# A change to a kernel

A Trainium2 kernel in Tile. Each change is traced through the code before it is run; then its result is given, and at the end why.

## The inputs

From the reference program:

~~~python
D_MODEL = 1024
BATCH = 1
SEQ = 512
DEPTH = 2
GLA_HEADS = 4
GLA_DK = D_MODEL // 2 // GLA_HEADS
GLA_DV = D_MODEL // GLA_HEADS
GLA_GATE_RANK = 16
GLA_TAU = 16.0
GLA_CHUNK = 64
NSA_HEADS = 16
NSA_GROUPS = 4
NSA_HPG = NSA_HEADS // NSA_GROUPS
NSA_HEAD_DIM = D_MODEL // NSA_HEADS
CMP_BLOCK = 32
CMP_STRIDE = 16
CMP_HIDDEN = 256
SLC_BLOCK = 64
SLC_TOP_N = 16
WINDOW = 512
Q_BLOCK = 128
ROPE_THETA = 500000.0
ROT_DIM = NSA_HEAD_DIM // 4
N_EXPERTS = 16
N_EXPERT_GROUPS = 4
EXPERTS_PER_GROUP = N_EXPERTS // N_EXPERT_GROUPS
TOP_K = 2
D_FF_EXPERT = D_MODEL // 4
DN_ALPHA = (2 * DEPTH) ** 0.25
DN_BETA = (8 * DEPTH) ** -0.25
LN_EPS = 1e-5
NEG = -1e30
BIG = 1e30
N_GLA_LAYERS = (DEPTH + 1) // 2
N_NSA_LAYERS = DEPTH // 2
GLA_IN = 2 * GLA_HEADS * GLA_DK + 2 * GLA_HEADS * GLA_DV + GLA_GATE_RANK
NSA_IN = NSA_HEADS * NSA_HEAD_DIM + 6 * NSA_GROUPS * NSA_HEAD_DIM + 3 * NSA_HEADS
kernel_name = 'hybrid_gla_nsa_moe_deepnorm'
_drawn_inputs = setup_inputs
def setup_inputs(seed: int = 0) -> dict:
    key = jax.random.key(seed)
    ks = jax.random.split(key, 20)
    f32 = jnp.float32
    def nrm(k, shape, scale):
        return jax.random.normal(k, shape, f32) * scale
    D = D_MODEL
    nG, nN = N_GLA_LAYERS, N_NSA_LAYERS
    cmp_in = CMP_BLOCK * NSA_HEAD_DIM
    return {
        'x': nrm(ks[0], (BATCH, SEQ, D), 1.0),
        'gla_w_in': nrm(ks[1], (nG, D, GLA_IN), D ** -0.5),
        'gla_w_gate_up': nrm(ks[2], (nG, GLA_GATE_RANK, GLA_HEADS * GLA_DK), GLA_GATE_RANK ** -0.5),
        'gla_b_gate': nrm(ks[3], (nG, GLA_HEADS * GLA_DK), 0.1),
        'gla_norm_g': 1.0 + nrm(ks[4], (nG, GLA_DV), 0.02),
        'gla_w_out': nrm(ks[5], (nG, GLA_HEADS * GLA_DV, D), DN_BETA * (GLA_HEADS * GLA_DV) ** -0.5),
        'nsa_w_in': nrm(ks[6], (nN, D, NSA_IN), D ** -0.5),
        'nsa_w_cmp_k1': nrm(ks[7], (nN, cmp_in, CMP_HIDDEN), cmp_in ** -0.5),
        'nsa_w_cmp_k2': nrm(ks[8], (nN, CMP_HIDDEN, NSA_HEAD_DIM), CMP_HIDDEN ** -0.5),
        'nsa_w_cmp_v1': nrm(ks[9], (nN, cmp_in, CMP_HIDDEN), cmp_in ** -0.5),
        'nsa_w_cmp_v2': nrm(ks[10], (nN, CMP_HIDDEN, NSA_HEAD_DIM), CMP_HIDDEN ** -0.5),
        'nsa_cmp_pe': nrm(ks[11], (nN, CMP_BLOCK, NSA_HEAD_DIM), 0.1),
        'nsa_w_out': nrm(ks[12], (nN, NSA_HEADS * NSA_HEAD_DIM, D), DN_BETA * (NSA_HEADS * NSA_HEAD_DIM) ** -0.5),
        'moe_w_router': nrm(ks[13], (D, N_EXPERTS), D ** -0.5),
        'moe_b_router': nrm(ks[14], (N_EXPERTS,), 0.01),
        'moe_w_gate': nrm(ks[15], (DEPTH, N_EXPERTS, D, D_FF_EXPERT), D ** -0.5),
        'moe_w_up': nrm(ks[16], (DEPTH, N_EXPERTS, D, D_FF_EXPERT), D ** -0.5),
        'moe_w_down': nrm(ks[17], (DEPTH, N_EXPERTS, D_FF_EXPERT, D), DN_BETA * D_FF_EXPERT ** -0.5),
        'ln_g': 1.0 + nrm(ks[18], (DEPTH, 2, D), 0.02),
        'ln_b': nrm(ks[19], (DEPTH, 2, D), 0.02),
    }
def setup_inputs(seed=0):
    import zlib
    import numpy as np
    out = dict(_drawn_inputs(seed))
    spreads = {}
    factors = {'gla_norm_g': 4.232, 'nsa_cmp_pe': 5.331}
    for name, (base, spread) in spreads.items():
        noise = np.random.default_rng([zlib.crc32(name.encode()), seed]).standard_normal(out[name].shape)
        drawn = base * np.exp(spread * noise) if base else spread * noise
        out[name] = __import__('jax').numpy.asarray(drawn.astype(out[name].dtype))
    for name, factor in factors.items():
        out[name] = (out[name] * factor).astype(out[name].dtype)
    return out
~~~

## The kernel

This version passes the check below. Parts that the changes do not touch are left out, as marked.

~~~python
import math
from contextlib import ExitStack, contextmanager
import concourse.bass as bass
import concourse.tile as tile
from concourse import mybir
from concourse._compat import with_exitstack
from concourse.masks import make_identity
F32 = mybir.dt.float32
F16 = mybir.dt.float16
BF16 = mybir.dt.bfloat16
I32 = mybir.dt.int32
U8 = mybir.dt.uint8
AF = mybir.ActivationFunctionType
OP = mybir.AluOpType
AX = mybir.AxisListType
P = 128
D = 1024
KT = 8
NT = 4
S = 512
WS = 64.0
IWS = 1.0 / WS
ALPHA = 4 ** 0.25
EPS = 1e-5
NE = 16
CAP = 96
# ... lines 27 to 33 stand in the diff
NHL = 4
HS = 16.0
NEG = -1e30
class Trunk:
    def __init__(self, ctx, tc, a, out):
        self.ctx, self.tc, self.nc, self.a, self.out = ctx, tc, tc.nc, a, out
        pool = lambda name, bufs, **kw: ctx.enter_context(tc.tile_pool(name=name, bufs=bufs, **kw))
        self.cst = pool("cst", 1)
        self.wp = pool("wp", 1)
        self.xp = pool("xp", 1)
        self.ps = pool("ps", 8, space=bass.MemoryType.PSUM)
        self.dr = pool("dr", 1, space=bass.MemoryType.DRAM)
        self.ph, self.big, self.na2 = None, None, 0
        self.wx, self.nwx, self.unit = None, 0, 0
        self.queue = []
        self.consts()
    @contextmanager
    def phase(self, name, na2=0):
        old = self.ph, self.big, self.na2
        with self.tc.tile_pool(name=name, bufs=1, reuse_waits="tile") as p:
            self.ph = p
            if na2:
                self.big, self.na2 = p, na2
            yield
        self.ph, self.big, self.na2 = old
    def later(self, *fns):
        self.queue.extend(fns)
    def pump(self, n=None):
        n = len(self.queue) if n is None else min(n, len(self.queue))
        for _ in range(n):
            self.queue.pop(0)()
    def drain(self):
        while self.queue:
            self.pump()
    def const(self, shape, dt, name):
        return self.cst.tile(shape, dt, name=name, tag=name)
    def bank(self, dt=F32):
        return self.ps.tile([P, 512] if dt == F32 else [P, 1024], dt, name="bank", tag="bank")
    def xtile(self, name):
        return self.xp.tile([P, D], F32, name=name, tag="x", bufs=5)
    def A2(self, name="A2"):
        return self.big.tile([P, D], F32, name=name, tag="A2", bufs=self.na2)
    def xt_tile(self, name="xt"):
        return self.xp.tile([P, 2, KT, P], F16, name=name, tag="T", bufs=5)
    def tmp(self, shape, dt, tag, bufs=2):
        return self.ph.tile(shape, dt, name=tag, tag=tag, bufs=bufs)
# ... lines 80 to 93 left out
    def bcast(self, name, row, n, pool=None, tag=None):
        t = (pool or self.cst).tile([P, n], F32, name=tag or name, tag=tag or name)
        self.nc.sync.dma_start(t, bass.AP(tensor=row.tensor, offset=row.offset, ap=[[0, P], [1, n]]))
        return t
    def ln_params(self, i):
        r = []
        for n in ("lng", "lnb"):
            row = self.a[n][i:i + 1]
            t = self.ph.tile([P, D], F32, name=n, tag="ln", bufs=2)
# ... lines 103 to 122 stand in the diff
        hl = self.const([P, 2, n], F16, name)
        nc.scalar.activation(hl[:, 0], src, AF.Copy, scale=scale)
        nc.vector.scalar_tensor_tensor(hl[:, 1], src, scale, hl[:, 0], op0=OP.mult, op1=OP.subtract)
        return hl
    def hilo(self, hi, lo, src):
        self.nc.scalar.activation(hi, src, AF.Copy)
        self.nc.vector.tensor_sub(lo, src, hi)
# ... lines 130 to 138 left out
        ps = self.bank()
# ... lines 140 to 145 left out
    def proj_moving(self, out, w, xt):
        nc = self.nc
        for k in range(KT):
            s = slice(k * 256, (k + 1) * 256)
            nc.tensor.matmul(out, xt[0][:, k], w[0][:, s], start=(k == 0), stop=False)
            nc.tensor.matmul(out, xt[0][:, k], w[1][:, s], start=False, stop=False)
            nc.tensor.matmul(out, xt[1][:, k], w[0][:, s], start=False, stop=(k == KT - 1))
    def load_x(self):
        nc, a = self.nc, self.a
        xT = [self.ph.tile([P, KT, S], F16, name=f"xT{i}", tag="xT", bufs=2) for i in range(2)]
        for k in range(0, KT, 2):
            st = self.wp.tile([P, 2048], F32, name="wst", tag="wst", bufs=NST)
# ... lines 158 to 166 left out
    def transpose_split(self, src, name):
        nc = self.nc
        xt = self.xt_tile(name)
        for half in range(2):
            ps = self.bank()
            for j in range(4):
                k = half * 4 + j
                nc.tensor.transpose(ps[:, j * P:(j + 1) * P], src[:, k * P:(k + 1) * P], self.identf)
            v = ps.rearrange("p (k t) -> p k t", k=4)
            self.hilo(xt[:, 0, half * 4:half * 4 + 4], xt[:, 1, half * 4:half * 4 + 4], v)
        return [xt[:, 0], xt[:, 1]]
    def rsqrt(self, v, n, name):
        nc = self.nc
        t = self.tmp([P, 3, n], F32, "rsq" + name, 2)
        y, u = t[:, 0], t[:, 1]
        nc.vector.tensor_scalar(u.bitcast(I32), v.bitcast(I32), 1, None, op0=OP.logical_shift_right)
        nc.vector.tensor_scalar(y.bitcast(I32), u.bitcast(I32), -1.0, float(0x5F3759DF), op0=OP.mult, op1=OP.add)
        for _ in range(3):
            nc.vector.scalar_tensor_tensor(u, y, -0.5, y, op0=OP.mult, op1=OP.mult)
# ... lines 186 to 224 stand in the diff
        xt = self.xT[t] = self.transpose_split(self.x[t], f"xt{t}")
        o = self.bank()[:, :NE]
        for k in range(KT):
            s = slice(k * NE, (k + 1) * NE)
# ... lines 229 to 235 stand in the diff
        W = a["gla_in"]
        wl = self.split_small(sm["gl"], KT * 16, "wl")
        wgu = self.const([16, 512], F32, "wgu")
        nc.sync.dma_start(wgu, a["gla_gu"])
        ps = self.bank()
        for k in range(KT):
            s = slice(k * 16, (k + 1) * 16)
            nc.tensor.matmul(ps[:16], wl[:, 0, s], xT[0][:, k, :], start=(k == 0), stop=False)
            nc.tensor.matmul(ps[:16], wl[:, 0, s], xT[1][:, k, :], start=False, stop=False)
            nc.tensor.matmul(ps[:16], wl[:, 1, s], xT[0][:, k, :], start=False, stop=(k == KT - 1))
# ... lines 246 to 287 left out
        q2, k2T, dec, PT = [None] * 4, [None] * 4, [], [None] * 4
# ... lines 289 to 363 left out
    def gla_out(self, q2, k2T, dec, PT, v, gr):
        nc = self.nc
        st = [None] * 4
        def heads(p):
# ... lines 368 to 371 left out
            for h in range(4):
                hs = slice(h * 256, (h + 1) * 256)
# ... lines 374 to 395 left out
            for h in range(4):
                hs = slice(h * 256, (h + 1) * 256)
# ... lines 398 to 411 left out
    def moe_consts(self):
        nc = self.nc
        ws = self.small["wr"]
# ... lines 415 to 430 left out
        self.before = self.const([P, P], F16, "before")
        nc.vector.tensor_scalar(self.before, jp, 0.0, None, op0=OP.is_gt)
        self.yslots = self.dr.tile([SLOTS, D], F32, name="yslots")
# ... lines 434 to 436 left out
    def route(self):
        nc = self.nc
        T = lambda shape, name, dt=F32: self.tmp(shape, dt, "rt_" + name, 1)
        V = nc.vector
        s = self.rs
        V.tensor_scalar(s, s, 0.5, 0.5, op0=OP.mult, op1=OP.add)
# ... lines 443 to 453 left out
        V.tensor_tensor(t2, t2, t3, op=OP.max)
# ... lines 455 to 469 left out
        V.tensor_scalar(pen, ing1, 1.0, 1e30, op0=OP.subtract, op1=OP.mult)
# ... lines 471 to 474 left out
        oh = T([P, 2, NT, NE], "oh")
# ... lines 476 to 478 left out
        o16 = T([P, NT, NE], "o16", F16)
        V.tensor_add(o16, oh[:, 0], oh[:, 1])
        pp = self.bank()
        for t in range(NT):
            for u in range(t + 1):
                nc.tensor.matmul(pp[:, t * NE:(t + 1) * NE], self.before if u == t else self.ones, o16[:, u],
                                 start=(u == 0), stop=(u == t))
        pc = pp[:, NT * NE:(NT + 1) * NE]
        for u in range(NT):
            nc.tensor.matmul(pc, self.ones, o16[:, u], start=(u == 0), stop=(u == NT - 1))
# ... lines 489 to 495 stand in the diff
        o2 = oh.rearrange("p c t e -> p c (t e)")
        V.tensor_mul(pr, o2, ov.rearrange("p t e -> p (t e)")[:, None, :].to_broadcast([P, 2, NT * NE]))
        sl = self.tmp([P, 2 * NT], F32, "rt_sl", 1)
        V.tensor_reduce(sl, pr.rearrange("p c (t e) -> p (c t) e", e=NE), axis=AX.X, op=OP.add)
        gi = self.tmp([P, 2 * NT], I32, "rt_gi", 2)
        V.tensor_scalar(gi, sl, float(SLOTS - 1), None, op0=OP.min)
        cm = self.tmp([P, 1], F32, "rt_cm", 1)
        V.tensor_reduce(cm, pc, axis=AX.X, op=OP.max)
        ci = self.tmp([P, 1], I32, "rt_ci", 2)
        V.tensor_copy(ci, cm)
        V.tensor_mul(pr, o2, s.rearrange("p t e -> p (t e)")[:, None, :].to_broadcast([P, 2, NT * NE]))
        gw = self.tmp([P, 2, NT], F32, "rt_gw", 2)
        V.tensor_reduce(gw.rearrange("p c t -> p (c t)"), pr.rearrange("p c (t e) -> p (c t) e", e=NE),
                        axis=AX.X, op=OP.add)
        sm = T([P, NT], "sm")
        V.tensor_add(sm, gw[:, 0], gw[:, 1])
        V.reciprocal(sm, sm)
        V.tensor_mul(gw, gw, sm[:, None, :].to_broadcast([P, 2, NT]))
        V.tensor_scalar(gw, gw, 1.0 / ALPHA, None, op0=OP.mult)
        gm = self.tmp([P, NT, NE], F32, "rt_gm", 2)
        V.tensor_mul(gm, oh[:, 0], gw[:, 0][:, :, None].to_broadcast([P, NT, NE]))
# ... lines 517 to 535 stand in the diff
            oh = self.tmp([P, NT, CAP], F16, "ohe", 3)
            for t in range(NT):
                nc.gpsimd.tensor_scalar(oh[:, t], self.icap, px[:, t, e:e + 1], None, op0=OP.is_equal)
            xh = self.tmp([P, 2, KT, CAP], F16, "xh", 2)
            for half in range(2):
                ps = self.bank()
                for j in range(4):
                    k = half * 4 + j
                    o = ps[:, j * CAP:(j + 1) * CAP]
                    for t in range(NT):
                        for i in range(2):
                            nc.tensor.matmul(o, xs[t][:, i, k * P:(k + 1) * P], oh[:, t], start=(t == 0 and i == 0),
# ... lines 548 to 560 stand in the diff
                    o = hp[:, (2 * i + fb) * CAP:(2 * i + fb + 1) * CAP]
                    for k in range(KT):
                        s = slice(k * 256 + fb * P, k * 256 + fb * P + P)
                        nc.tensor.matmul(o, w[0][:, s], xh[:, 0, k], start=(k == 0), stop=False)
                        nc.tensor.matmul(o, w[1][:, s], xh[:, 0, k], start=False, stop=False)
                        nc.tensor.matmul(o, w[0][:, s], xh[:, 1, k], start=False, stop=(k == KT - 1))
            sg = self.tmp([P, 2 * CAP], F32, "sg", 2)
            nc.scalar.activation(sg, hp[:, :2 * CAP], AF.Silu, scale=IWS)
            h = self.tmp([P, 2 * CAP], F32, "h", 2)
            nc.vector.scalar_tensor_tensor(h, hp[:, 2 * CAP:4 * CAP], HS * IWS, sg, op0=OP.mult, op1=OP.mult)
            hh = self.tmp([P, 2, 2, CAP], F16, "hh", 2)
            h3 = h.rearrange("p (f c) -> p f c", f=2)
# ... lines 573 to 578 stand in the diff
                for fb in range(2):
                    s = slice(fb * D + n * 512, fb * D + n * 512 + 512)
# ... lines 581 to 617 stand in the diff
                              for i in range(3))
                hh = self.A2("dhh").bitcast(F16).rearrange("p (i f s) -> p i f s", i=2, f=2)
                for fb in range(2):
                    ps = []
                    for w in (wg, wu):
                        b = self.bank()
                        for t in range(NT):
                            o = b[:, t * P:(t + 1) * P]
                            for k in range(KT):
                                s = slice(k * 256 + fb * P, k * 256 + fb * P + P)
                                nc.tensor.matmul(o, w[0][:, s], xT[t][0][:, k], start=(k == 0), stop=False)
                                nc.tensor.matmul(o, w[1][:, s], xT[t][0][:, k], start=False, stop=False)
                                nc.tensor.matmul(o, w[0][:, s], xT[t][1][:, k], start=False, stop=(k == KT - 1))
                        ps.append(b)
                    sg = self.A2("dsg")
                    nc.scalar.activation(sg[:, :S], ps[0], AF.Silu, scale=IWS)
                    nc.vector.scalar_tensor_tensor(sg[:, S:], ps[1], HS * IWS, sg[:, :S], op0=OP.mult, op1=OP.mult)
                    self.hilo(hh[:, 0, fb], hh[:, 1, fb], sg[:, S:])
                for t in range(NT):
                    ts = slice(t * P, (t + 1) * P)
                    for n in range(2):
                        py = self.bank()
                        for fb in range(2):
                            s = slice(fb * D + n * 512, fb * D + n * 512 + 512)
# ... lines 642 to 648 stand in the diff
        T = lambda shape, name, dt=BF16: self.tmp(shape, dt, name, 1)
        self.identb = T([P, P], "identb")
        nc.vector.tensor_copy(self.identb, self.identf)
# ... lines 652 to 677 left out
        nc.vector.tensor_add(x2, x2, w)
    def k_layout(self, kt, kf):
        nc = self.nc
# ... lines 681 to 700 stand in the diff
        rc = sm["rc"].rearrange("p (t d) -> p t d", t=NT)
        rs = sm["rs"].rearrange("p (t d) -> p t d", t=NT)
        ngw = self.split_small(sm["ng"], KT * 48, "ngs")
        kcA, kcB, vc = PT([P, P], "kcA"), PT([P, P], "kcB"), PT([P, 129], "vc")
        kA = [PT([P, 4, S], f"kA{b}") for b in range(2)]
        kB = [PT([P, 4, S], f"kB{b}") for b in range(2)]
        V = [[PT([P, 4, 129], f"V{b}{t}") for t in range(NT)] for b in range(2)]
        qA = [PT([P, NT, 4, P], f"qA{g}") for g in range(4)]
        qB = [PT([P, NT, S], f"qB{g}") for g in range(4)]
        gate = PT([P, NT, 16, 3], "gate", F32)
        PE = lambda shape, name, dt=F16: self.ph.tile(shape, dt, name=name, tag="pe", bufs=5)
        pl = {k: PE([P, 2, 8, 130], "pl" + k) for k in "kv"}
        flat = lambda v: v.rearrange("p j h d -> p (j h d)")
        def gates():
            gb = self.bank()
            for t in range(NT):
                o = gb[:, t * 48:(t + 1) * 48]
                for k in range(KT):
                    s = slice(k * 48, (k + 1) * 48)
                    nc.tensor.matmul(o, xt[t][0][:, k], ngw[:, 0, s], start=(k == 0), stop=False)
                    nc.tensor.matmul(o, xt[t][0][:, k], ngw[:, 1, s], start=False, stop=False)
                    nc.tensor.matmul(o, xt[t][1][:, k], ngw[:, 0, s], start=False, stop=(k == KT - 1))
            g1 = gate.rearrange("p t h b -> p (t h b)")
            nc.scalar.activation(g1, gb[:, :NT * 48], AF.Tanh, scale=0.5 * IWS)
            nc.vector.tensor_scalar(g1, g1, 0.5, 0.5, op0=OP.mult, op1=OP.add)
        def evac_c(kind):
            def evac(tp, ps):
                cf = PE([P, 8, 2, 64], "cf", F32)
                src = ps.rearrange("p j h d -> p (j h) d")
                nc.scalar.activation(cf[:, :, 0], src, AF.Copy, scale=IWS)
                nc.scalar.activation(cf[:, :, 1], src, AF.Copy, scale=IWS)
                def post(j):
                    pt = self.bank()
                    for g in range(4):
                        nc.tensor.transpose(pt[:, g * P:(g + 1) * P], cf[:, j * 4 + g].rearrange("p a d -> p (a d)"),
                                            self.identf)
                    t = tp * 2 + j
                    for par in range(2):
                        r = slice(par * 64, par * 64 + 64)
                        sv = pt[r].rearrange("p (g c o e) -> p g c o e", g=4, o=8, e=2)[:, :, :, :, par]
                        dv = lambda i: pl[kind][r, i, :, 0:128].rearrange(
                            "p o (g c) -> p g c o", g=4)[:, :, t * 8:t * 8 + 8]
                        for g in range(4):
                            nc.scalar.copy(dv(0)[:, g], sv[:, g])
                            nc.vector.tensor_sub(dv(1)[:, g], sv[:, g], dv(0)[:, g])
# ... lines 746 to 748 left out
        def compress(kind, b, w):
            p = pl[kind]
            if b == 0:
                pe = sm["pe"].rearrange("p (s o) -> p o s", s=2)
                nc.scalar.copy(p[:, 0, :, 128:130], pe)
                nc.vector.tensor_sub(p[:, 1, :, 128:130], pe, p[:, 0, :, 128:130])
                hm[kind] = T([P, 2, 2, P], "hm" + kind), self.split_small(sm["w2" + kind], 128, "w2" + kind)
            h, w2 = hm[kind]
            o = self.bank()[:, :129]
            for j in range(16):
                ws = slice(j * P, (j + 1) * P)
                rhs = [p[:, i, j % 8, j // 8:j // 8 + 129] for i in range(2)]
                nc.tensor.matmul(o, w[0][:, ws], rhs[0], start=(j == 0), stop=False)
                nc.tensor.matmul(o, w[0][:, ws], rhs[1], start=False, stop=False)
                nc.tensor.matmul(o, w[1][:, ws], rhs[0], start=False, stop=(j == 15))
            bias = T([P, 1], "cb", F32, 2)
            nc.vector.tensor_scalar(bias, o[:, 128:129], IWS, None, op0=OP.mult)
            hx = T([P, 2, P], "hx", F32, 2)
            nc.vector.tensor_scalar(hx[:, 0], o[:, 0:128], IWS, bias, op0=OP.mult, op1=OP.add)
            nc.scalar.activation(hx[:, 1], hx[:, 0], AF.Tanh, scale=0.5)
            nc.vector.scalar_tensor_tensor(hx[:, 0], hx[:, 1], 1.0, hx[:, 0], op0=OP.add, op1=OP.mult)
            self.hilo(h[:, b, 0], h[:, b, 1], hx[:, 0])
            if b == 1:
                self.later(lambda: compress2(kind))
        def compress2(kind):
            h, w2 = hm[kind]
            po = self.bank()[:, :64]
            for b in range(2):
                ws = slice(b * 64, (b + 1) * 64)
# ... lines 778 to 792 left out
            def post():
                pt = self.bank(F16)
                nc.tensor.transpose(pt[:, 0:128], kt[:, 0:128], self.ident)
# ... lines 796 to 801 stand in the diff
            def evac(tp, ps):
                kf = T([P, 2, 4, 64], "kf", F32, 2)
                nc.scalar.activation(flat(kf), flat(ps), AF.Copy, scale=IWS)
                self.rope(kf, bc(rc, tp), bc(rs, tp), [P, 2, 4, 8])
                kt = PE([P, 8, 198], "kt")
# ... lines 807 to 809 left out
                def post(i, n):
                    pt = self.bank(F16)
                    for jh in range(8):
                        nc.tensor.transpose(pt[:n, jh * P:(jh + 1) * P], kt[:, jh, i * 128:i * 128 + n], self.ident)
                    dst = (kA, kB)[i][b][:n, :, tp * 256:(tp + 1) * 256].rearrange("p g (j k) -> p g j k", j=2)
                    src = pt[:n].rearrange("p (j g k) -> p g j k", j=2, g=4)
                    if i == 0:
                        nc.scalar.copy(dst, src)
                    else:
                        nc.vector.tensor_copy(dst, src)
# ... lines 820 to 831 left out
        def evac_q(g):
            def evac(tp, ps):
# ... lines 834 to 838 left out
                for j in range(2):
                    qt = QT[g][:, tp * 2 + j]
                    nc.scalar.copy(qt[:, :, 64:128], qf[:, j])
                    nc.vector.tensor_sub(qt[:, :, 0:64], qf[:, j], qt[:, :, 64:128])
                def post():
                    pt = self.bank(F16)
                    for j in range(2):
                        for h in range(4):
                            nc.tensor.transpose(pt[:, (j * 4 + h) * P:(j * 4 + h + 1) * P],
# ... lines 848 to 854 stand in the diff
            mm = T([P, 3, NT, 4], "mm", F32, 2)
            def cmp():
                mc = self.bank()
# ... lines 858 to 861 left out
                        c = (t * 4 + h) * 32
                        nc.tensor.matmul(mc[:, c:c + 32], qA[g][:, t, h], kcA[:, g * 32:(g + 1) * 32], start=False,
                                         stop=(t == 3 and h == 3), skip_group_check=True)
# ... lines 865 to 874 stand in the diff
                        nc.tensor.matmul(o, qA[g][:, t, h0 + i], kA[b][:, g, :n], start=True, stop=False)
                        nc.tensor.matmul(o[:, n - P:], self.identb, self.mq, start=False, stop=True)
                    nc.vector.tensor_reduce(mm[:, b, t, h0:h0 + hb], sc[:, :hb * n].rearrange("p (h n) -> p h n", h=hb),
                                            axis=AX.X, op=OP.max)
            def fin():
                mt = QT[g][:, :, :, 128:134].rearrange("p t h (b e) -> p b t h e", b=3)
                nc.vector.tensor_scalar(mt[:, :, :, :, 0], mm, -1.0, None, op0=OP.mult)
                nc.vector.scalar_tensor_tensor(mt[:, :, :, :, 1], mm, -1.0, mt[:, :, :, :, 0], op0=OP.mult,
                                               op1=OP.subtract)
            def post(tp):
                pt = self.bank(F16)
                for j in range(2):
                    for h in range(4):
                        c = (j * 4 + h) * P
                        nc.tensor.transpose(pt[:70, c:c + P], QT[g][:, tp * 2 + j, h, 64:134], self.ident)
                nc.scalar.copy(qB[g][:70, tp * 2:tp * 2 + 2].rearrange("p t q -> p (t q)"), pt[:70])
# ... lines 891 to 900 stand in the diff
            for j in range(2):
# ... lines 902 to 921 stand in the diff
        return kcA, kcB, vc, kA, kB, V, qA, qB, gate
    def nsa_attn(self, T, kcA, kcB, vc, kA, kB, V, qA, qB, gate):
        nc = self.nc
# ... lines 925 to 927 left out
        def split(hi, lo, src, diag):
# ... lines 929 to 935 left out
        def cmp_scores(t):
# ... lines 937 to 939 left out
            for g in range(4):
                gs = slice(g * 32, (g + 1) * 32)
# ... lines 942 to 950 left out
        def scores(t, g, b):
            ph = self.wp.tile([P, 4, 2, S], F16, name="ph", tag="wst", bufs=NST)
            for j in range(t, -1, -1):
                st = self.bank()
# ... lines 955 to 965 left out
        def pv(t, g, b, ph):
            ob = self.bank()
            for h in range(4):
                hs = slice(h * P, (h + 1) * P)
# ... lines 970 to 975 left out
        def cmp_pv(g, pch):
            gs = slice(g * 32, (g + 1) * 32)
            ob = self.bank()
            for h in range(4):
                hs = slice(h * P, (h + 1) * P)
# ... lines 981 to 1000 left out
        order = [(t, g, b) for t in (3, 2, 1, 0) for g in range(4) for b in range(2)]
# ... lines 1002 to 1030 left out
def trunk_kernel(ctx: ExitStack, tc: tile.TileContext, a, out, stage=99):
# ... lines 1032 to 1035 left out
    for layer in range(2):
        if layer == 0:
            with m.phase("gla", 8):
                with m.phase("glap"):
                    g = m.gla(m.load_x())
                with m.phase("glao"):
                    m.out_proj_begin([m.load_unit(a["gla_out"][u]) for u in range(4)], *m.ln_params(0))
                    m.gla_out(*g)
        else:
# ... lines 1045 to 1055 stand in the diff
def layout(inputs):
    import numpy as np
    f = {k: np.ascontiguousarray(np.asarray(v)) for k, v in inputs.items()}
# ... lines 1059 to 1063 left out
    gw = f["gla_w_in"][0]
    nw = f["nsa_w_in"][0]
    x = f["x"][0]
    half = 8
# ... lines 1068 to 1082 left out
    wg, wu, wd = f["moe_w_gate"], f["moe_w_up"], f["moe_w_down"]
# ... lines 1084 to 1106 left out
~~~

## The check

Each version is built for the chip and then run in the instruction-level simulator with its race detector on. The run must end, and the outputs must be finite and agree with the reference within bounds. A version can fail by a data race, a semaphore race, a deadlock, NaN or inf, wrong values, a read of memory that it has not written, or a refusal by the build. The simulator fills memory that was never written with NaN and refuses most reads of bytes that still belong to an earlier tile. Tile gives a tile its slot at its first write; tiles of one tag take their slots in the order in which the code first writes them, while other ready work may be reordered; a deadlock over slots is found when the kernel is built.

## Change 1, to the kernel above

~~~diff
--- before.py
+++ after.py
@@ -27,7 +27,8 @@
 SLOTS = NE * CAP
 GTOP = 16.0
 NWX = 3
-PUMP = 4
+PUMP = 5
+NSA_FIRST = (4, 6, 8, 0)
 WCH = 2
 NB = 12
 NST = 3
@@ -103,20 +104,23 @@
             self.nc.sync.dma_start(t, bass.AP(tensor=row.tensor, offset=row.offset, ap=[[0, P], [1, D]]))
             r.append(t)
         return r
-    def load_unit(self, src):
-        nc = self.nc
+    def load_unit(self, src, after=(), wx=True):
+        nc, tc = self.nc, self.tc
         i = self.unit
         self.unit += 1
         st = self.wp.tile([P, 2048], F32, name="wst", tag="wst", bufs=NST)
         nc.sync.dma_start(st, src)
-        if self.wx is not None and i % (NHL + self.nwx) >= NHL:
+        if wx and self.wx is not None and i % (NHL + self.nwx) >= NHL:
             hl = self.wx.tile([P, 2, 2048], F16, name="whx", tag="whx", bufs=self.nwx)
         else:
             hl = self.wp.tile([P, 2, 2048], F16, name="whl", tag="whl", bufs=NHL)
-        for c in range(WCH):
-            s = slice(c * 2048 // WCH, (c + 1) * 2048 // WCH)
-            nc.scalar.activation(hl[:, 0, s], st[:, s], AF.Copy, scale=WS)
-            nc.vector.scalar_tensor_tensor(hl[:, 1, s], st[:, s], WS, hl[:, 0, s], op0=OP.mult, op1=OP.subtract)
+        with ExitStack() as order:
+            for ins in after:
+                order.enter_context(tc.issue_after(ins.ins))
+            for c in range(WCH):
+                s = slice(c * 2048 // WCH, (c + 1) * 2048 // WCH)
+                nc.scalar.activation(hl[:, 0, s], st[:, s], AF.Copy, scale=WS)
+                nc.vector.scalar_tensor_tensor(hl[:, 1, s], st[:, s], WS, hl[:, 0, s], op0=OP.mult, op1=OP.subtract)
         return hl[:, 0], hl[:, 1]
     def split_small(self, src, n, name, scale=WS):
         nc = self.nc
@@ -186,39 +190,45 @@
             nc.vector.tensor_mul(u, u, v)
             nc.vector.scalar_tensor_tensor(y, u, 1.5, y, op0=OP.add, op1=OP.mult)
         return y
-    def layer_norm(self, r, sums, lng, lnb, t):
-        nc = self.nc
+    def ln_stats(self, r, half):
+        if half == 0:
+            self.bn = self.tmp([P, 2, 6], F32, "bn", 4)
+        self.nc.vector.bn_stats(self.bn[:, half], r[:, half * 512:half * 512 + 512])
+    def layer_norm(self, r, lng, lnb):
+        nc = self.nc
+        V = nc.vector
         st = self.tmp([P, 6], F32, "lnst", 4)
-        if len(sums) == 2:
-            nc.vector.tensor_scalar(st[:, 0:1], sums[0], sums[1], -1.0 / D, op0=OP.add, op1=OP.mult)
-        else:
-            nc.vector.tensor_scalar(st[:, 0:1], sums[0], -1.0 / D, None, op0=OP.mult)
-        junk = self.tmp([P, D], F16, "junk", 1)
-        nc.scalar.activation(junk, r, AF.Square, bias=st[:, 0:1], accum_out=st[:, 1:2])
-        nc.vector.tensor_scalar(st[:, 2:3], st[:, 1:2], 1.0 / D, EPS / (ALPHA * ALPHA), op0=OP.mult, op1=OP.add)
-        y = self.rsqrt(st[:, 2:3], 1, "l")
-        nc.vector.scalar_tensor_tensor(r, r, st[:, 0:1], lng, op0=OP.add, op1=OP.mult)
-        nc.vector.scalar_tensor_tensor(r, r, y, lnb, op0=OP.mult, op1=OP.add)
-        return r
+        mean, v, u, z = st[:, 0:1], st[:, 2:3], st[:, 3:4], st[:, 4:5]
+        V.bn_aggr(st[:, 0:2], self.bn.rearrange("p a b -> p (a b)"))
+        V.tensor_scalar(v, st[:, 1:2], 2.0 ** 26, EPS / (ALPHA * ALPHA) * 2.0 ** 26, op0=OP.mult, op1=OP.add)
+        V.tensor_scalar(u.bitcast(I32), v.bitcast(I32), 1, None, op0=OP.logical_shift_right)
+        V.tensor_scalar(z.bitcast(I32), u.bitcast(I32), -1.0, float(0x5F3759DF) - 2.0 ** 31, op0=OP.mult, op1=OP.add)
+        for c in (3.0, 12.0, 768.0):
+            V.tensor_scalar(u, v, z, z, op0=OP.mult, op1=OP.mult)
+            V.scalar_tensor_tensor(z, u, c, z, op0=OP.subtract, op1=OP.mult)
+        for h in range(2):
+            s = slice(h * 512, h * 512 + 512)
+            V.scalar_tensor_tensor(r[:, s], r[:, s], mean, lng[:, s], op0=OP.subtract, op1=OP.mult)
+            V.scalar_tensor_tensor(r[:, s], r[:, s], z, lnb[:, s], op0=OP.mult, op1=OP.add)
     def out_proj_begin(self, w, lng, lnb):
         self.op = w, lng, lnb
-        self.oT, self.xT, self.sums = [None] * NT, [None] * NT, [None] * NT
+        self.oT, self.xT = [None] * NT, [None] * NT
         self.rs = self.xp.tile([P, NT, NE], F32, name="rs", tag="rs", bufs=2)
     def out_proj(self, t, half):
         nc = self.nc
         w, lng, lnb = self.op
         if half == 0:
             self.r = self.xtile(f"r{t}")
-            self.sums[t] = self.tmp([P, 2], F32, "rsum", 4)
-        r, sums = self.r, self.sums[t]
+        r = self.r
         ps = self.bank()
         for u in range(2):
             self.proj_moving(ps[:, u * 256:(u + 1) * 256], w[half * 2 + u], self.oT[t])
         hs = slice(half * 512, half * 512 + 512)
-        nc.vector.scalar_tensor_tensor(r[:, hs], ps, IWS / ALPHA, self.x[t][:, hs], op0=OP.mult, op1=OP.add,
-                                       accum_out=sums[:, half:half + 1])
+        nc.vector.scalar_tensor_tensor(r[:, hs], ps, IWS / ALPHA, self.x[t][:, hs], op0=OP.mult, op1=OP.add)
+        self.ln_stats(r, half)
         if half == 1:
-            self.x[t] = self.layer_norm(r, [sums[:, 0:1], sums[:, 1:2]], lng, lnb, t)
+            self.layer_norm(r, lng, lnb)
+            self.x[t] = r
             self.later(lambda: self.finish(t))
     def finish(self, t):
         nc = self.nc
@@ -229,7 +239,7 @@
             nc.tensor.matmul(o, xt[0][:, k], self.wr[:, 0, s], start=(k == 0), stop=False)
             nc.tensor.matmul(o, xt[0][:, k], self.wr[:, 1, s], start=False, stop=False)
             nc.tensor.matmul(o, xt[1][:, k], self.wr[:, 0, s], start=False, stop=(k == KT - 1))
-        nc.scalar.activation(self.rs[:, t], o, AF.Tanh, scale=0.5 * IWS)
+        self.scored = nc.scalar.activation(self.rs[:, t], o, AF.Tanh, scale=0.5 * IWS)
     def gla(self, xT):
         nc, a = self.nc, self.a
         sm = self.small
@@ -489,7 +499,7 @@
         pos = pp[:, :NT * NE].rearrange("p (t e) -> p t e", t=NT)
         px = self.tmp([P, NT, NE], F32, "rt_px", 2)
         V.scalar_tensor_tensor(px, pos, 1.0, o16, op0=OP.add, op1=OP.mult)
-        V.tensor_scalar(px, px, -1.0, None, op0=OP.add)
+        self.routed = V.tensor_scalar(px, px, -1.0, None, op0=OP.add)
         ov = T([P, NT, NE], "ov")
         V.tensor_add(ov, px, self.ebase[:, None, :].to_broadcast([P, NT, NE]))
         pr = T([P, 2, NT * NE], "pr")
@@ -517,19 +527,28 @@
         g2 = T([P, NT, NE], "g2")
         V.tensor_mul(g2, oh[:, 1], gw[:, 1][:, :, None].to_broadcast([P, NT, NE]))
         V.tensor_add(gm, gm, g2)
-        return px, gi, gw, gm, ci
-    def moe(self, layer, xT, lng, lnb, last=False):
+        fit = T([P, 1], "fit")
+        V.tensor_scalar(fit, cm, float(CAP), None, op0=OP.is_le)
+        gs = T([P, NT, NE], "gs")
+        V.tensor_scalar(gs, gm, fit, None, op0=OP.mult)
+        gh = self.tmp([P, NT, NE, 2], F16, "rt_gh", 1)
+        V.tensor_copy(gh[..., 0], gs)
+        V.tensor_sub(gh[..., 1], gs, gh[..., 0])
+        return px, gi, gh, gm, ci
+    def moe(self, layer, xT, lng, lnb, prefetch=None):
         nc, a = self.nc, self.a
-        px, gi, gw, gm, ci = self.route()
+        px, gi, gh, gm, ci = self.route()
         xs = []
         for t in range(NT):
             v = self.tmp([P, 2, D], F16, "xs", NT)
-            self.hilo(v[:, 0], v[:, 1], self.x[t])
+            nc.scalar.activation(v[:, 0], self.x[t], AF.Copy)
+            nc.gpsimd.tensor_sub(v[:, 1], self.x[t], v[:, 0])
             xs.append(v)
         W, XH = {}, {}
         def load(e):
             if e < NE:
-                W[e] = [self.load_unit(a["moe"][layer, e, i]) for i in range(3)]
+                after = (self.routed, self.scored) if e == 1 else ()
+                W[e] = [self.load_unit(a["moe"][layer, e, i], after) for i in range(3)]
         def dispatch(e):
             if e >= NE:
                 return
@@ -548,13 +567,18 @@
                                              stop=(t == NT - 1 and i == 1))
                 v = ps[:, :4 * CAP].rearrange("p (k c) -> p k c", k=4)
                 self.hilo(xh[:, 0, half * 4:half * 4 + 4], xh[:, 1, half * 4:half * 4 + 4], v)
-            XH[e] = xh
+            o = ps[:CAP, 4 * CAP:4 * CAP + 2]
+            for t in range(NT):
+                nc.tensor.matmul(o, oh[:, t], gh[:, t, e], start=(t == 0), stop=(t == NT - 1))
+            g = self.tmp([P, 3], F32, "gslot", 2)
+            nc.scalar.activation(g[:CAP, 1:3], o, AF.Copy, scale=IWS / HS, accum_out=g[:CAP, 0:1])
+            XH[e] = xh, g[:CAP, 0:1]
         load(0)
         dispatch(0)
         load(1)
         for e in range(NE):
             wg, wu, wd = W.pop(e)
-            xh = XH.pop(e)
+            xh, gs = XH.pop(e)
             hp = self.bank()
             for i, w in enumerate((wg, wu)):
                 for fb in range(2):
@@ -573,6 +597,8 @@
             self.hilo(hh[:, 0], hh[:, 1], h3)
             dispatch(e + 1)
             load(e + 2)
+            if e == NE - 2 and prefetch:
+                prefetch()
             y = self.A2("y")
             for n in range(2):
                 py = self.bank()
@@ -581,37 +607,22 @@
                     nc.tensor.matmul(py[:CAP], hh[:, 0, fb], wd[0][:, s], start=(fb == 0), stop=False)
                     nc.tensor.matmul(py[:CAP], hh[:, 0, fb], wd[1][:, s], start=False, stop=False)
                     nc.tensor.matmul(py[:CAP], hh[:, 1, fb], wd[0][:, s], start=False, stop=(fb == 1))
-                nc.scalar.activation(y[:CAP, n * 512:(n + 1) * 512], py[:CAP], AF.Copy, scale=IWS / HS)
+                nc.scalar.activation(y[:CAP, n * 512:(n + 1) * 512], py[:CAP], AF.Copy, scale=gs)
             nc.sync.dma_start(self.yslots[e * CAP:(e + 1) * CAP, :], y[:CAP])
-        fs = []
+        for c, t in ((0, 0), (0, 1), (1, 0), (0, 2), (1, 1), (0, 3), (1, 2), (1, 3)):
+            j = c * NT + t
+            nc.gpsimd.indirect_dma_start(
+                out=self.x[t], out_offset=None, in_=self.yslots[:],
+                in_offset=bass.IndirectOffsetOnAxis(ap=gi[:, j:j + 1], axis=0), compute_op=OP.add)
+        self.dense_moe(layer, xT, gm, ci)
         for t in range(NT):
-            y = self.wp.tile([P, 2, D], F32, name="yg", tag="wst", bufs=NST)
-            for c in range(2):
-                j = c * NT + t
-                nc.gpsimd.indirect_dma_start(
-                    out=y[:, c], out_offset=None, in_=self.yslots[:],
-                    in_offset=bass.IndirectOffsetOnAxis(ap=gi[:, j:j + 1], axis=0))
-            f = self.A2("f")
-            nc.scalar.activation(f, y[:, 0], AF.Copy, scale=gw[:, 0, t:t + 1])
-            nc.vector.scalar_tensor_tensor(f, y[:, 1], gw[:, 1, t:t + 1], f, op0=OP.mult, op1=OP.add)
-            fs.append(f)
-        self.dense_moe(layer, xT, gm, ci, fs)
-        xo = []
-        for t in range(NT):
-            sums = self.tmp([P, 2], F32, "rsum", 4)
-            r = self.xtile(f"r{t}")
-            nc.vector.scalar_tensor_tensor(r, self.x[t], 1.0, fs[t], op0=OP.mult, op1=OP.add,
-                                           accum_out=sums[:, 0:1])
-            self.x[t] = self.layer_norm(r, [sums[:, 0:1]], lng, lnb, t)
-            if not last:
-                xo.append(self.transpose_split(self.x[t], f"xt{t}"))
-        return xo
-    def dense_moe(self, layer, xT, gm, ci, fs):
+            for half in range(2):
+                self.ln_stats(self.x[t], half)
+            self.layer_norm(self.x[t], lng, lnb)
+    def dense_moe(self, layer, xT, gm, ci):
         nc, tc, a = self.nc, self.tc, self.a
         load = nc.values_load(ci[0:1, 0:1], min_val=0, max_val=2 * S)
         with tc.If(load > CAP):
-            for t in range(NT):
-                nc.vector.memset(fs[t], 0.0)
             nc.vector.tensor_scalar(gm, gm, IWS / HS, None, op0=OP.mult)
             with tc.For_i(0, NE, 1) as e:
                 wg, wu, wd = (self.load_unit(a["moe"][layer, bass.ds(e, 1), i].rearrange("o p f -> (o p) f"))
@@ -642,7 +653,7 @@
                             nc.tensor.matmul(py, hh[:, 0, fb, ts], wd[0][:, s], start=(fb == 0), stop=False)
                             nc.tensor.matmul(py, hh[:, 0, fb, ts], wd[1][:, s], start=False, stop=False)
                             nc.tensor.matmul(py, hh[:, 1, fb, ts], wd[0][:, s], start=False, stop=(fb == 1))
-                        f = fs[t][:, n * 512:(n + 1) * 512]
+                        f = self.x[t][:, n * 512:(n + 1) * 512]
                         nc.vector.scalar_tensor_tensor(f, py, gm[:, t, bass.ds(e, 1)], f, op0=OP.mult, op1=OP.add)
     def nsa_consts(self):
         nc = self.nc
@@ -681,20 +692,20 @@
         nc.scalar.copy(kt[..., 0:64], kf)
         nc.vector.tensor_copy(kt[..., 64:128], kt[..., 0:64])
         nc.vector.tensor_sub(kt[..., 128:192], kf, kt[..., 0:64])
-    def nsa(self, xt):
+    def nsa(self, first):
         nc, a = self.nc, self.a
         self.nsa_consts()
         base = self.ph
         T = lambda shape, name, dt=F16, bufs=1: self.tmp(shape, dt, name, bufs)
         PT = lambda shape, name, dt=F16: base.tile(shape, dt, name=name, tag=name, bufs=1)
         with self.phase("nsap"):
-            n = self.nsa_proj(xt, T, PT)
+            n = self.nsa_proj(first, T, PT)
             self.drain()
         with self.phase("nsaa", 2):
             self.out_proj_begin([self.load_unit(a["nsa_out"][u]) for u in range(4)], *self.ln_params(2))
             self.nsa_attn(T, *n)
         return self.xT
-    def nsa_proj(self, xt, T, PT):
+    def nsa_proj(self, first, T, PT):
         nc, a = self.nc, self.a
         sm = self.small
         W = a["nsa_in"]
@@ -796,6 +807,7 @@
                 nc.tensor.transpose(pt[:70, 128:256], kt[:, 128:198], self.ident)
                 nc.scalar.copy(kcA, pt[:, 0:128])
                 nc.scalar.copy(kcB[:70], pt[:70, 128:256])
+                maxima(0)
             self.later(post)
         bc = lambda t, tp: t[:, tp * 2:tp * 2 + 2][:, :, None, :].to_broadcast([P, 2, 4, 8])
         def evac_k(b):
@@ -848,7 +860,7 @@
                                                 QT[g][:, tp * 2 + j, h, 0:128], self.ident)
                     nc.scalar.copy(flat(qA[g][:, tp * 2:tp * 2 + 2]), pt)
                 self.later(post)
-                if tp == 1:
+                if tp == 1 and g:
                     maxima(g)
             return evac
         def maxima(g):
@@ -865,10 +877,10 @@
                 m = mm[:, 2].rearrange("p t h -> p (t h)")
                 nc.vector.tensor_reduce(m, mc.rearrange("p (a c) -> p a c", c=32), axis=AX.X, op=OP.max)
                 nc.vector.tensor_scalar(m, m, -30000.0, None, op0=OP.max)
-            def part(t, b):
+            def part(t, b, h1):
                 n = (t + 1) * P
                 hb = (4, 2, 1, 1)[t]
-                for h0 in range(0, 4, hb):
+                for h0 in range(h1, h1 + (4, 4, 2, 2)[t], hb):
                     sc = self.bank()
                     for i in range(hb):
                         o = sc[:, i * n:(i + 1) * n]
@@ -891,10 +903,10 @@
             self.later(cmp)
             for t in range(NT):
                 for b in range(2):
-                    self.later(lambda t=t, b=b: part(t, b))
+                    for h1 in range(0, 4, (4, 4, 2, 2)[t]):
+                        self.later(lambda t=t, b=b, h1=h1: part(t, b, h1))
             self.later(fin, lambda: post(0), lambda: post(1))
-        steps = [("c", "k", 4), ("c", "v", 5), ("k", 0, 6), ("v", 0, 7), ("k", 1, 8), ("v", 1, 9)]
-        steps += [("q", g, g) for g in range(4)]
+        steps = [("c", "k"), ("k", 0), ("k", 1), ("q", 0)]
         evacs = {"c": evac_c, "k": evac_k, "v": evac_v, "q": evac_q}
         def project(kind, arg, w, tp):
             ps = self.bank()
@@ -902,20 +914,31 @@
                 self.proj_moving(ps[:, j * 256:(j + 1) * 256], w, xt[tp * 2 + j])
             self.pump(PUMP)
             evacs[kind](arg)(tp, ps.rearrange("p (j h d) -> p j h d", j=2, d=64))
-        ws = [self.load_unit(W[steps[i][2]]) for i in range(4)]
+        ws = first
+        xt = [None] * NT
         for tp in range(2):
+            ps = [self.bank() for _ in range(4)]
+            for j in range(2):
+                t = tp * 2 + j
+                xt[t] = self.transpose_split(self.x[t], f"xt{t}")
+                for i in range(4):
+                    self.proj_moving(ps[i][:, j * 256:(j + 1) * 256], ws[i], xt[t])
+                    if j == 0:
+                        self.pump(PUMP)
             for i in range(4):
-                project(steps[i][0], steps[i][1], ws[i], tp)
-        srcs = [a["ck1"][0], a["ck1"][1], W[8], a["cv1"][0], a["cv1"][1], W[9]] + [W[g] for g in range(4)]
-        run = [("k", 0), ("k", 1), steps[4], ("v", 0), ("v", 1)] + steps[5:]
+                evacs[steps[i][0]](steps[i][1])(tp, ps[i].rearrange("p (j h d) -> p j h d", j=2, d=64))
+        srcs = [a["ck1"][0], a["ck1"][1], W[1], W[2], W[3], W[5], W[7], W[9], a["cv1"][0], a["cv1"][1]]
+        run = [("ck", 0), ("ck", 1), ("q", 1), ("q", 2), ("q", 3), ("c", "v"), ("v", 0), ("v", 1), ("cv", 0), ("cv", 1)]
         ws = [self.load_unit(srcs[i]) for i in range(2)]
         gates()
         for i, r in enumerate(run):
             if i + 2 < len(srcs):
                 ws.append(self.load_unit(srcs[i + 2]))
-            if len(r) == 2:
-                self.pump()
-                compress(*r, ws[i])
+            if r[0] in ("ck", "cv"):
+                if i == 0:
+                    self.pump()
+                compress(r[0][1], r[1], ws[i])
+                self.pump(PUMP)
             else:
                 for tp in range(2):
                     project(r[0], r[1], ws[i], tp)
@@ -1045,11 +1068,14 @@
             if stage < 2:
                 break
             with m.phase("nsa"):
-                m.nsa(m.xT)
+                m.nsa(first)
         if stage >= 2 * layer + 1:
             with m.phase(f"moe{layer}", 6), tc.tile_pool(name=f"wx{layer}", bufs=1, reuse_waits="tile") as wx:
                 m.wx, m.nwx = wx, NWX
-                m.xT = m.moe(layer, m.xT, *m.ln_params(2 * layer + 1), last=bool(layer))
+                def prefetch():
+                    first.extend(m.load_unit(a["nsa_in"][u], wx=False) for u in NSA_FIRST)
+                first = []
+                m.moe(layer, m.xT, *m.ln_params(2 * layer + 1), prefetch=None if layer else prefetch)
                 m.wx = None
     for t in range(NT):
         nc.sync.dma_start(out[t * P:(t + 1) * P, :], m.x[t])
~~~

### Trace

1. The diff, in order.
 - Constants: `PUMP` 4 to 5, new `NSA_FIRST = (4, 6, 8, 0)`.
 - `load_unit`: `after` and `wx` arguments; tags `wst` (3), `whl` (4), `whx` (3).
 - `layer_norm`: new tile `bn`, `bn_stats`/`bn_aggr`, a new rsqrt, in place on r. `rsum` and `junk` go.
 - `out_proj`, `finish`, `route`: names `scored` and `routed`; new tiles `fit`, `gs`, `rt_gh`.
 - `moe`: slot gates in PSUM columns 384:386, tile `gslot`, a `prefetch` at e = 14, accumulating gathers into `self.x[t]`, no `yg` or `f` tiles.
 - `dense_moe`: accumulates into `self.x[t]`.
 - `nsa_proj`: transposes and the first four projections interleaved, four banks held, new step order, `maxima(0)` moved.
 - Trunk: the list `first`, filled in layer 0's MoE and read in layer 1's NSA.

2. rsqrt. Is the sign trick sound? The seed bits are magic − u − 2^31, so z = −y0. With c = 3, z = (v·y0² − 3)(−y0) = 2·y1. With c = 12, v·z² = 4v·y1², so z = −8·y1(3 − v·y1²) = −16·y2. With c = 768, v·z² = 256v·y2², so z = 4096·y2(3 − v·y2²) = 8192·y3. v carries 2^26, whose root is 8192, so z is 1/sqrt(var + eps'). `subtract mean` matches the positive mean of `bn_aggr`. Closed.

3. Slot gates. Columns 384 and 385 lie in the same 2 KiB bank as the four 96-column outputs. The four groups of that half are complete and `self.hilo(... v)` is traced before the gate matmuls. `start=True` clears bits and not data, as the Trainium skill's PSUM page states, so the finished outputs survive. The operands are `oh[:, t]` [128, 96] and `gh[:, t, e]` [128, 2], giving [96, 2]. The ScalarE read scales by IWS/HS, and `accum_out` sums the hi and lo parts into `g[:CAP, 0:1]`. The y activation then reads that as a [96, 1] fp32 scale. Every byte read has been written. Empty slots have gate 0 and finite py, so y = 0. Closed.

4. Overflow arithmetic. `fit` is 0 when cm > 96, so gs and y are 0 and the gathers add zero. The dense branch then adds its own terms to x with gm, which is not multiplied by `fit`. This replaces the removed memset of fs. Values agree on both branches.

5. Accumulating gathers. Two of them name `self.x[0]`: (0,0) and (1,0). The skill's DMA page says that an accumulate must wait for an earlier DMA's semaphore. Both are plain Tile accesses to one tile and are traced as such, so the write-after-write pair gets its wait. Earlier readers of x (the ScalarE copy and GpSimd subtraction into `xs`) are also tracked. All 1536 rows of `yslots` are written before the gathers. Closed.

6. `after=(self.routed, self.scored)`. `routed` is set in `route()`, before `load(1)`; `scored` is set by `finish`. The edges run from VectorE to VectorE and from ScalarE to ScalarE, towards earlier instructions. No cycle comes from them.

7. The prefetch and the `whl` slots. At e = 14, `load(16)` does nothing, then `prefetch()` runs four `load_unit(..., wx=False)`. All four take tag `whl`, which has `bufs=NHL` = 4. Their readers are `self.proj_moving(ps[i]..., ws[i], xt[t])` in `nsa_proj`, with `ws = first`. Those units therefore hold all four `whl` slots from the prefetch until NSA's projections. Do the slots become free at all? Expert 15's units are loaded at e = 13 and read at e = 15, and that work does not depend on the prefetch, so the prefetch can wait and then get them.

8. Who else wants `whl` in between? `self.dense_moe(layer, xT, gm, ci)` is traced after e = 15. Its `For_i` body calls `load_unit` three times with the default `wx=True`. The choice is `i % (NHL + self.nwx) >= NHL`, so i % 7 of 4, 5 or 6 goes to `whx`, and 0 to 3 goes to `whl`. `self.unit` also advances in the prefetch.

9. Count units. GLA's input has 3088 columns, 16 of them taken through `sm["gl"]`. The other 3072 at 256 per unit make 12 units, though the calls themselves are in omitted lines. `load_x` draws `wst` directly and adds none in its printed part. `gla_out` adds 4, total 16. MoE adds 48, units 16 to 63. The prefetch takes 64 to 67. Dense takes 68, 69 and 70, whose residues are 5, 6 and 0: `whx`, `whx`, `whl`. Before the change dense took 64 to 66, residues 1, 2, 3: three `whl` tiles with no long-lived holder, which fits 4 slots.

10. How far does this depend on the omitted count? With G GLA units the first dense residue is (G + 56) % 7 = G % 7. All three avoid `whl` only if G % 7 = 4, for example G = 11. The width gives 12, residue 5.

11. Can unit 70 get a slot anyway? `whl` tiles are first written in code order, so the four prefetched tiles come first. Their release needs NSA's matmuls. Those matmuls also take `xt[t]`, transposed from `self.x[t]`, which is layer-normed in place after the dense branch updates `self.x[t]`. The `If` is scheduled as one unit, so NSA cannot start before it. Unit 70 waits for a release that waits for the `If` holding unit 70. Whether the branch is taken at run time does not matter, since its slots are allocated at build. The cycle is closed.

12. Remaining places. x tag: MoE no longer takes new x tiles, so 4 live plus one r fit 5 slots. T tag: layer 0's `xT` ends with the dense branch, then NSA takes 4 of 5. PSUM in `nsa_proj`: four banks held, four left for transposes and pumped work. `maxima(0)` is queued by the compression's `post`, after `kcA` and `kcB` are written; k1 was evacuated earlier. Layer 1 has no prefetch, so its dense loads find free slots.

13. Weighing. Arithmetic, gates and accumulation hold. The fault met first is the slot cycle of steps 7 to 11: four `whl` slots held across the dense branch by `first`, with the branch's third unit needing one. It is found at build and is independent of schedule; only the omitted GLA unit count leaves doubt. The forecast is a deadlock.

Verdict before the run: it deadlocks (chance of passing: 12 in 100).

### Result

The version deadlocked.

~~~text
DeadlockException: Deadlock detected!
Tile whl_6215 (needed by I-6185, BassTileConditionalBlock from kernel.py::625) is waiting for a slot of tag 'whl' (without tag= or offset=, a tile's tag is its name) of pool 'wp' (bufs=4); all of that tag's slots are held by whl_5981, whl_5988, whl_5995, whl_6002.
If the tiles on a line above must be live at the same time, raise bufs= for their tag or give some of them another tag.
  line 1129, in kernel: with tile.TileContext(nc) as tc:
~~~

## Trying a fix

Steps 7 to 11 found it: whl_5981, whl_5988, whl_5995 and whl_6002 are the prefetched units, and whl_6215, needed by conditional block I-6185, is the dense unit left to `whl`. Dense loads must all take `whx`, whose three slots no prefetched unit holds.

~~~diff
--- before.py
+++ after.py
@@ -111,5 +111,5 @@
         st = self.wp.tile([P, 2048], F32, name="wst", tag="wst", bufs=NST)
         nc.sync.dma_start(st, src)
-        if wx and self.wx is not None and i % (NHL + self.nwx) >= NHL:
+        if wx and self.wx is not None and (wx == "all" or i % (NHL + self.nwx) >= NHL):
             hl = self.wx.tile([P, 2, 2048], F16, name="whx", tag="whx", bufs=self.nwx)
         else:
@@ -626,5 +626,5 @@
             nc.vector.tensor_scalar(gm, gm, IWS / HS, None, op0=OP.mult)
             with tc.For_i(0, NE, 1) as e:
-                wg, wu, wd = (self.load_unit(a["moe"][layer, bass.ds(e, 1), i].rearrange("o p f -> (o p) f"))
+                wg, wu, wd = (self.load_unit(a["moe"][layer, bass.ds(e, 1), i].rearrange("o p f -> (o p) f"), wx="all")
                               for i in range(3))
                 hh = self.A2("dhh").bitcast(F16).rearrange("p (i f s) -> p i f s", i=2, f=2)
~~~

The branch then draws three `whx` tiles against `NWX = 3`. Earlier `whx` holders belong to experts, whose matmuls need nothing from the branch, so all three slots come free, in either layer. No space is added. The three count is exact, with no spare slot. The remaining doubt is a second fault behind the deadlock: the reordered NSA projections rest on queue and tile counts in left-out lines. A pass is the likelier outcome. Chance of passing: 77 in 100.

The patched version read memory that it had not written, or went out of bounds.

~~~text
RuntimeError: Attempt to read data for sbuf tensor plv_6817 (id: 466) accessed memory that's potentially conflicting with
  - QT_7878 (line 722, id: 510)
~~~

### A second try, on top of the first

The run shows that the first fault is gone: the build gets through, and a second fault, which it hid, now shows. `plv_6817` is `pl["v"]`; `QT_7878` comes from the `PE` lambda, also tag `pe`, whose slots rotate. Change 1 turned the full pump before each compression into one at `i == 0`. Each `maxima` queues 16 calls, while a projection pumps 5. Recounted, with likely two posts per half for `c` and none for `v`, 19 calls remain at `compress("v", 0)`, and the last four are the `c`, `v` posts that fill `pl["v"]`. The compression writes only columns 128:130 and reads the rest, bytes left by a `QT`. Those posts must be traced first: pump fully before the first compression of either kind, where `r[1]` is 0.

~~~diff
--- before.py
+++ after.py
@@ -936,5 +936,5 @@
                 ws.append(self.load_unit(srcs[i + 2]))
             if r[0] in ("ck", "cv"):
-                if i == 0:
+                if r[1] == 0:
                     self.pump()
                 compress(r[0][1], r[1], ws[i])
~~~

The full pump empties whatever stands in the queue, so the four posts write `plv` before its reads, however long the backlog is. The `k` compression behaves as before. The 19 calls include the rest of `maxima(2)` or `maxima(3)`, whose inputs are already traced; their `QT` tiles end before `plv` takes a slot, so five `pe` slots suffice. Wrong values or a fault in left-out lines could still show, since NSA has not yet run through. A pass is likelier. Chance of passing: 82 in 100.

The patched version passed the check.

The run confirms both patches together; the first did not pass alone, the second was not run alone, and nothing ran on a chip. Together they cure both faults. "must all take `whx`" is too strong: by step 9's count, which rests on left-out lines, prefetching two units would also do, since the dense units would then be 66 to 68, with residues 3, 4 and 5, and the one left to `whl` would find a slot that no prefetched unit holds. The post counts guess at left-out lines; by them the other 15 calls are all from `maxima(3)`. Given up are the spread of those 19 calls and `whl` for dense loads.

## Why change 1 failed

A tile waits while every slot of its tag is held, and a holder whose last reader must wait for a conditional block cannot free a slot for a tile inside it. The rule comes from the build's message, from tiles of one tag being first written in code order and from the block being scheduled as one unit. Before the change nothing that outlived the block held `whl`, so the dense loads found free slots. The repair keeps all three of them off that tag.

The second fault has its own rule. A deferred call counts only from the point where the queue runs it: a read traced ahead of the writes that it needs gets no wait on them and finds what those bytes held before, here what the slot's last tile left. Before the change, the line `self.pump()` stood in front of every `compress` call, so a backlog of any length was traced first. With that pump kept only for the first compression, safety depended on how many calls the projections had queued. The last patch empties the queue again before the first compression of each kind.

On a chip. The build stops while the instructions are being ordered, so no program exists and nothing reaches a chip.

The trace in hindsight. The forecast was right. Steps 7, 8 and 11 decided it. Step 9's total, and so its residues, rests on left-out GLA calls; step 10 admits this, and its exception, G % 7 = 4, is recounted correctly. The result settles that doubt: at least one dense load took `whl`. Step 9 also says that before the change dense took "64 to 66, residues 1, 2, 3", which is right under its count of 16 units before the MoE. Step 12's closing of PSUM and the queued `maxima(0)` rests partly on left-out lines; the first result did not test it, and the patched version passed with both as they were. The trace did not follow the queue as far as the `v` compression, where the second fault lay behind the deadlock.

To carry over. When a change prefetches tiles for a later phase, list every request for the same tag traced between their first write and their last read, including those in a conditional block, and check that a slot remains without waiting for that later phase. When it replaces a full emptying of a queue of deferred work by partial ones, count the backlog at each reader, or empty the queue before the first read that depends on it.
